# A change to a kernel

A Trainium2 kernel in Tile. Each change is traced through the code before it is run; then its result is given, and at the end why.

## The inputs

From the reference program:

~~~python
D_MODEL = 1024
BATCH = 1
SEQ = 256
DEPTH = 2
CHUNK = 64
N_MIXERS = 2
N_CONV_LAYERS = (DEPTH + 1) // 2
N_RET_LAYERS = DEPTH // 2
CONV_WIDTH = 31
RET_HEADS = 4
RET_QK_DIM = D_MODEL
RET_V_DIM = 2 * D_MODEL
RET_HEAD_QK = RET_QK_DIM // RET_HEADS
RET_HEAD_V = RET_V_DIM // RET_HEADS
ROPE_BASE = 10000.0
N_GROUPS = 4
EXPERTS_PER_GROUP = 8
N_EXPERTS = N_GROUPS * EXPERTS_PER_GROUP
TOP_K_IN_GROUP = 2
EXPERT_FF = D_MODEL // 2
DEEPNORM_ALPHA = (2.0 * DEPTH) ** 0.25
DEEPNORM_BETA = (8.0 * DEPTH) ** -0.25
LN_EPS = 1e-5
kernel_name = "hybrid_conv_retention_hmoe_deepnorm"
_drawn_inputs = setup_inputs
def setup_inputs(seed: int = 0) -> dict:
    key = jax.random.key(seed)
    ks = jax.random.split(key, 26)
    D, F = D_MODEL, EXPERT_FF
    nrm = jax.random.normal
    f32 = jnp.float32
    x = nrm(ks[0], (BATCH, SEQ, D), f32)
    offset = jax.random.randint(ks[1], (BATCH, 1), 0, 4096, dtype=jnp.int32)
    positions = (offset + jnp.arange(SEQ, dtype=jnp.int32)[None, :]).astype(jnp.int32)
    Lc, Lr = N_CONV_LAYERS, N_RET_LAYERS
    return {
        "x": x,
        "positions": positions,
        "conv_w_pw1": nrm(ks[2], (Lc, D, 2 * D), f32) * D ** -0.5,
        "conv_b_pw1": nrm(ks[3], (Lc, 2 * D), f32) * 0.02,
        "conv_w_dw": nrm(ks[4], (Lc, CONV_WIDTH, D), f32) * CONV_WIDTH ** -0.5,
        "conv_b_dw": nrm(ks[5], (Lc, D), f32) * 0.02,
        "conv_ln_g": 1.0 + 0.05 * nrm(ks[6], (Lc, D), f32),
        "conv_ln_b": nrm(ks[7], (Lc, D), f32) * 0.02,
        "conv_w_pw2": nrm(ks[8], (Lc, D, D), f32) * D ** -0.5 * DEEPNORM_BETA,
        "conv_b_pw2": nrm(ks[9], (Lc, D), f32) * 0.02,
        "ret_w_qkvg": nrm(ks[10], (Lr, D, 2 * RET_QK_DIM + 2 * RET_V_DIM), f32) * D ** -0.5,
        "ret_gn_g": 1.0 + 0.05 * nrm(ks[11], (Lr, RET_V_DIM), f32),
        "ret_gn_b": nrm(ks[12], (Lr, RET_V_DIM), f32) * 0.02,
        "ret_w_o": nrm(ks[13], (Lr, RET_V_DIM, D), f32) * RET_V_DIM ** -0.5 * DEEPNORM_BETA,
        "ln1_g": 1.0 + 0.05 * nrm(ks[14], (DEPTH, D), f32),
        "ln1_b": nrm(ks[15], (DEPTH, D), f32) * 0.02,
        "ln2_g": 1.0 + 0.05 * nrm(ks[16], (DEPTH, D), f32),
        "ln2_b": nrm(ks[17], (DEPTH, D), f32) * 0.02,
        "moe_w_grp": nrm(ks[18], (DEPTH, D, N_GROUPS), f32) * D ** -0.5,
        "moe_b_grp": nrm(ks[19], (DEPTH, N_GROUPS), f32) * 0.01,
        "moe_w_route": nrm(ks[20], (DEPTH, D, N_EXPERTS), f32) * D ** -0.5,
        "moe_b_route": nrm(ks[21], (DEPTH, N_EXPERTS), f32) * 0.01,
        "moe_w_gate": nrm(ks[22], (DEPTH, N_EXPERTS, D, F), f32) * D ** -0.5,
        "moe_w_up": nrm(ks[23], (DEPTH, N_EXPERTS, D, F), f32) * D ** -0.5,
        "moe_w_down": nrm(ks[24], (DEPTH, N_EXPERTS, F, D), f32) * F ** -0.5 * DEEPNORM_BETA,
    }
def setup_inputs(seed=0):
    import zlib
    import numpy as np
    out = dict(_drawn_inputs(seed))
    spreads = {}
    factors = {'conv_b_pw1': 5.773,
     'conv_b_dw': 4.317,
     'conv_ln_g': 3.234,
     'conv_ln_b': 6.319,
     'conv_b_pw2': 3.246,
     'ret_gn_g': 4.44,
     'ret_gn_b': 8.0,
     'moe_b_grp': 8.0,
     'moe_b_route': 6.7}
    for name, (base, spread) in spreads.items():
        noise = np.random.default_rng([zlib.crc32(name.encode()), seed]).standard_normal(out[name].shape)
        drawn = base * np.exp(spread * noise) if base else spread * noise
        out[name] = __import__('jax').numpy.asarray(drawn.astype(out[name].dtype))
    for name, factor in factors.items():
        out[name] = (out[name] * factor).astype(out[name].dtype)
    return out
~~~

## The kernel

This version passes the check below. Parts that the changes do not touch are left out, as marked.

~~~python
import math
from collections import deque
from contextlib import ExitStack
import concourse.bass as bass
import concourse.tile as tile
from concourse import mybir
from concourse.masks import make_identity
from concourse._compat import with_exitstack
F32 = mybir.dt.float32
F32R = mybir.dt.float32r
BF = mybir.dt.bfloat16
I32 = mybir.dt.int32
AF = mybir.ActivationFunctionType
OP = mybir.AluOpType
AX = mybir.AxisListType
P = 128
D = 1024
T = 256
KT = 8
DEPTH = 2
NE = 32
FF = 512
CAP = 64
CW = 31
NH = 4
VD = 2048
ALPHA = (2.0 * DEPTH) ** 0.25
EPS = 1e-5
RING = 10
T4 = 9
SPLIT = 4
WARM = [11, 8, 8, 10, 22, 3, 14, 2]
YB = 2
TAPS_PE = [2, 2, 2, 2, 2, 2, 2, 14]
TAPS_POOL = [11, 12, 11, 8, 12, 11, 12, 7]
NCC = 262
GT = 5
DG = 4
GATED_AT = 12
DKN = 384
class Weights:
    def __init__(self, nc, ringp, splitp, pieces):
        self.nc, self.ringp, self.splitp, self.pieces = nc, ringp, splitp, pieces
        self.loaded = 0
        self.tiles, self.parts = {}, {}
        self.order = [2 * i + j for i, (_, sp) in enumerate(pieces) if sp for j in range(2)]
        self.nsplit = 0
        self.nused = 0
        self.at = 0
        self.between = []
        self.stop = len(pieces)
    def load(self, n=1):
        for _ in range(n):
# ... lines 54 to 56 left out
            t = self.ringp.tile([P, 2048], F32, tag="ring", name=f"w{self.loaded}")
# ... lines 58 to 68 left out
    def ahead(self, n, pool=False):
        while self.nsplit - self.nused < n and self.nsplit < len(self.order):
            u = self.order[self.nsplit]
            i, j = divmod(u, 2)
            if i >= min(self.loaded, self.stop):
                return
            w = self.tiles[i][:, 2 * j:2 * j + 2]
            hi = self.splitp.tile([P, 2, 512], F32R, tag="hi", name=f"h{u}")
            lo = self.splitp.tile([P, 2, 512], F32R, tag="lo", name=f"l{u}")
            self.nc.scalar.activation(hi, w, AF.Copy)
            (self.nc.gpsimd if pool else self.nc.vector).tensor_tensor(lo, w, hi.bitcast(F32), op=OP.subtract)
            self.parts[u] = (hi, lo)
            self.nsplit += 1
            if j:
                self.tiles.pop(i)
                self.load()
    def half(self):
        u = self.order[self.nused]
        self.nused += 1
        self.at = u // 2 + 1
        return self.parts.pop(u)
    def take(self):
        i = self.at
        self.at += 1
        return self.tiles.pop(i)
def col_pieces(w, cols, rows, split):
    v = w.rearrange("(k p) f -> p k f", p=P)
    return [(v[:, 4 * r:4 * r + 4, 512 * c:512 * c + 512], split) for c, r in zip(cols, rows)]
@with_exitstack
def trunk(ctx, tc, a, out):
    nc = tc.nc
    ET = mybir.EngineType
    V, S, G, PE = nc.vector, nc.scalar, nc.gpsimd, nc.tensor
    ctx.enter_context(tc.manual_schedule(engines={ET.PE, ET.Activation, ET.DVE, ET.Pool}))
    consts = ctx.enter_context(tc.tile_pool(name="consts", bufs=1))
    ringp = ctx.enter_context(tc.tile_pool(name="ring", bufs=RING))
    splitp = ctx.enter_context(tc.tile_pool(name="split", bufs=SPLIT))
    small = ctx.enter_context(tc.tile_pool(name="small", bufs=2))
    handp = ctx.enter_context(tc.tile_pool(name="hand", bufs=4))
    psum = ctx.enter_context(tc.tile_pool(name="psum", bufs=2, space=bass.MemoryType.PSUM))
    def acc1(name):
        return psum.tile([P, 512], F32, tag="acc", name=name, bufs=4)
    def hand(name, dt):
        return handp.tile([P, 4, T], dt, tag="hd", name=name)
    def sm1(name, dt=F32):
        return psum.tile([P, 512], dt, tag="sm", name=name, bufs=4)
    pieces = []
    pw1 = a["conv_w_pw1"][0].rearrange("(k p) f -> p k f", p=P)
    for c in range(KT):
        pieces.append(([pw1[:, :, g * D + c * P:g * D + c * P + P] for g in (1, 0)], False))
    pieces += col_pieces(a["conv_w_pw2"][0], [0, 1, 0, 1], [0, 0, 1, 1], True)
    def moe_pieces(L):
        wg = a["moe_w_gate"][L].rearrange("e (p k) f -> e p k f", k=KT)
        wu = a["moe_w_up"][L].rearrange("e (p k) f -> e p k f", k=KT)
        wd = a["moe_w_down"][L].rearrange("e (p k) f -> e p k f", k=4)
        o = []
        for e in range(NE):
            for j in range(2):
                o.append((wg[e, :, 4 * j:4 * j + 4, :], True))
                o.append((wu[e, :, 4 * j:4 * j + 4, :], True))
                if 0 < e < NE - 1:
                    o.append((wd[e - 1, :, 2 * j:2 * j + 2, :], False))
        return o + [(wd[e, :, 2 * j:2 * j + 2, :], False) for e in (NE - 2, NE - 1) for j in range(2)]
    pieces += moe_pieces(0)
    ends = [len(pieces)]
    pieces += col_pieces(a["ret_w_qkvg"][0], [c for c in range(12) for _ in range(2)], [0, 1] * 12, True)
    pieces += col_pieces(a["ret_w_o"][0], [0, 1] * 4, [0, 0, 1, 1, 2, 2, 3, 3], True)
    pieces += moe_pieces(1)
    ends.append(len(pieces))
    W = Weights(nc, ringp, splitp, pieces)
    cur = consts.tile([P, 2, D], F32, name="cur")
    cstk = ExitStack()
    cp = cstk.enter_context(tc.tile_pool(name="conv", bufs=1))
    pt = cp.tile([P, KT, 36], F32, name="pt")
    S.dma_start(pt, a["conv_par"])
    xT = cp.tile([P, KT, T], F32, tag="xTt", name="xT")
    def load_x(q):
        nc.sync.dma_start(xT[:, 4 * q:4 * q + 4], a["xT"][:, 4 * q:4 * q + 4])
    load_x(0)
    W.between.append(lambda: load_x(1))
    W.load(3)
    for tt in range(2):
        nc.sync.dma_start(cur[:, tt], a["x"][0, tt * P:(tt + 1) * P, :])
    cc = consts.tile([P, NCC], F32, name="cc")
    nc.sync.dma_start(cc, a["cc"])
    wrt = consts.tile([P, DEPTH, KT, 36], F32, name="wrt")
    nc.sync.dma_start(wrt, a["router_w"])
    brt = consts.tile([1, DEPTH, 36], F32, name="brt")
# ... lines 157 to 159 left out
    slot = cc[:, 257:258]
# ... lines 161 to 163 left out
    onesb = consts.tile([P, P], BF, name="onesb")
    V.memset(onesb, 1.0)
    def warm(n):
        ps = sm1("warm").rearrange("p (a b) -> p a b", a=4)
        for _ in range(n):
            PE.matmul(ps, onesb, onesb[:, None, :].to_broadcast([P, 4, P]), start=True, stop=True)
    warm(WARM[0])
    ident = consts.tile([P, P], F32, name="ident")
    make_identity(nc, ident)
    identb = consts.tile([P, P], BF, name="identb")
    G.tensor_copy(identb, ident)
    onesf = consts.tile([P, P], F32, name="onesf")
    G.memset(onesf, 1.0)
    epsc = consts.tile([P, 1], F32, name="epsc")
    G.memset(epsc, EPS)
    hpi = consts.tile([P, 1], F32, name="hpi")
    G.memset(hpi, math.pi / 2)
    triub = consts.tile([P, P], BF, name="triub")
    cosT = consts.tile([P, T], F32, name="cosT")
    sinT = consts.tile([P, T], F32, name="sinT")
    def row_bcast(src, n):
        return bass.AP(tensor=src.tensor, offset=src.offset, ap=[[0, P], [1, n]])
    def load_ln(pool, which, L, tag="ln"):
        t = pool.tile([P, 2, D], F32, tag=tag, name=f"{which}{L}")
        nc.sync.dma_start(t[:, 0], row_bcast(a[which + "_g"][L], D))
        nc.sync.dma_start(t[:, 1], row_bcast(a[which + "_b"][L], D))
        return t[:, 0], t[:, 1]
    def layer_stats(tt, halves, name):
        st = small.tile([P, 2, 6], F32, tag="bst", name=name + "st")
        for n in range(2):
            V.bn_stats(st[:, n], halves[n])
        mv = small.tile([P, 2], F32, tag="mv", name=name + "mv")
        V.bn_aggr(mv, st)
        std = small.tile([P, 1], F32, tag="std", name=name + "sd")
        S.activation(std, mv[:, 1:2], AF.Sqrt, bias=epsc)
        return mv, std
    def layer_norm(tt, halves, g, b, st):
        mv, std = st
        r = small.tile([P, 1], F32, tag="rst", name=f"r{tt}")
        for n in range(2):
            hs = slice(n * 512, (n + 1) * 512)
            V.scalar_tensor_tensor(cur[:, tt, hs], halves[n], mv[:, 0:1], g[:, hs], op0=OP.subtract, op1=OP.mult)
            if n == 0:
                V.reciprocal(r, std)
        for n in range(2):
            hs = slice(n * 512, (n + 1) * 512)
            V.scalar_tensor_tensor(cur[:, tt, hs], cur[:, tt, hs], r, b[:, hs], op0=OP.mult, op1=OP.add)
    def preload(f):
        t = small.tile([P, 1], F32, tag="pre", name="pre")
        S.activation(t, epsc, f)
    def transposes(tt, evac):
        v = cur[:, tt].rearrange("t (k p) -> t k p", p=P)
        for q in range(2):
            ps = sm1(f"tr{tt}{q}").rearrange("p (a b) -> p a b", a=4)
            for k in range(4):
                PE.transpose(ps[:, k], v[:, q * 4 + k], ident)
            evac(ps, tt, q)
    def rotary_tables(rp):
        if True:
            big = rp.tile([P, 2, D], F32, tag="ln", name="rot")
# ... lines 224 to 232 left out
            def top(v, bits):
                m, ex = math.frexp(v)
                return math.ldexp(math.floor(m * 2.0 ** bits) / 2.0 ** bits, ex)
# ... lines 236 to 242 left out
            def rnd(o, i, m):
                nc.gpsimd.tensor_scalar(o, i, m, None, op0=OP.add)
                nc.gpsimd.tensor_scalar(o, o, m, None, op0=OP.subtract)
            def sub(part, c):
                nc.gpsimd.tensor_scalar(tmp, part, c, None, op0=OP.mult)
                nc.gpsimd.tensor_tensor(ang, ang, tmp, op=OP.subtract)
# ... lines 249 to 265 left out
            def finish():
                nc.scalar.activation(sinT, ang, AF.Sin)
                nc.scalar.activation(tmp, ang, AF.Abs)
                nc.scalar.activation(cosT, tmp, AF.Sin, bias=hpi, scale=-1.0)
            return finish
    mark = {}
    def conv(front):
        bp2 = cp.tile([P, D], F32, name="bp2")
        nc.sync.dma_start(bp2, row_bcast(a["conv_b_pw2"][0], D))
        lg, lb = load_ln(cp, "ln1", 0)
        h = cp.tile([P, KT, T + CW - 1], F32, tag="h", name="h")
        G.memset(h[:, :, 0:CW - 1], 0.0)
        cv = cp.tile([P, KT, T], F32, name="cv")
        shift = cp.tile([P, T], F32, name="shift")
        dgs, sums, gps, ws, sqs, pws = {}, {}, {}, {}, {}, {}
        stat = sm1("stat")
        def taps(c):
            a, b = TAPS_PE[c], TAPS_PE[c] + TAPS_POOL[c]
            return range(a), range(a, b), range(b, CW)
        def tap(c, k):
            return h[:, c, k:k + T], pt[:, c, k:k + 1]
        def diags(c):
            n = TAPS_PE[c]
            dgs[c] = cp.tile([P, n, P], F32, tag=f"dg{n}", bufs=DG if n < 6 else 1, name=f"dg{c}")
            for k in range(n):
                if c < DG or c == KT - 1:
                    V.tensor_scalar(dgs[c][:, k], ident, pt[:, c, k:k + 1], None, op0=OP.mult)
                else:
                    S.activation(dgs[c][:, k], ident, AF.Copy, scale=pt[:, c, k:k + 1])
        def pointwise(c):
            w = W.take()
            ps = sm1(f"pw1_{c}").rearrange("p (a b) -> p a b", a=2)
            for g in range(2):
                for kt in range(KT):
                    PE.matmul(ps[:, 1 - g], w[:, g, kt], xT[:, kt], start=kt == 0, stop=kt == KT - 1)
                    if g == 0 and kt == 5 and c:
                        pe_taps(c - 1)
            W.load()
            pws[c] = ps
        def sigmoid(c):
            sg = cp.tile([P, T], F32, tag="sg", name=f"sg{c}", bufs=2)
            S.activation(sg, pws[c][:, 1], AF.Sigmoid, bias=pt[:, c, 35:36])
            return sg
        def gated(c, sg):
            ps = pws.pop(c)
            V.scalar_tensor_tensor(h[:, c, CW - 1:], ps[:, 0], pt[:, c, 34:35], sg, op0=OP.add, op1=OP.mult)
        def pe_taps(c):
            sums[c] = (acc1(f"dwa{c}"), acc1(f"dwb{c}"))
            n = TAPS_PE[c]
            for k in range(n):
                PE.matmul(sums[c][0][:, :T], dgs[c][:, k], tap(c, k)[0], start=k == 0, stop=k == n - 1,
                          skip_group_check=True)
        def side_taps(c, lo, hi):
            for k in list(taps(c)[1])[lo:hi]:
                src, wk = tap(c, k)
                if c not in gps:
                    gps[c] = cp.tile([P, T], F32, tag="gp", name=f"gp{c}", bufs=2)
                    S.activation(gps[c], src, AF.Identity, bias=pt[:, c, 31:32], scale=wk)
                else:
                    t = cp.tile([P, T], F32, tag="gt", name=f"gt{c}_{k}", bufs=GT)
                    S.activation(t, src, AF.Copy, scale=wk)
                    G.tensor_tensor(gps[c], gps[c], t, op=OP.add)
        def main_taps(c, lo, hi):
            for i, k in list(enumerate(taps(c)[2]))[lo:hi]:
                src, wk = tap(c, k)
                o = sums[c][1 if i < 2 else 1 - i % 2][:, :T]
                if i:
                    V.scalar_tensor_tensor(o, src, wk, o, op0=OP.mult, op1=OP.add)
                elif c > 1:
                    V.scalar_tensor_tensor(o, src, wk, shift, op0=OP.mult, op1=OP.add)
                else:
                    V.tensor_scalar(o, src, wk, None, op0=OP.mult)
        def merge(c, part):
            V.tensor_tensor(cv[:, c], sums[c][1 - part][:, :T], cv[:, c] if part else gps[c], op=OP.add)
        def square(c):
            sqs[c] = cp.tile([P, T], F32, tag="sq", name=f"sq{c}", bufs=2)
            S.activation(sqs[c], cv[:, c], AF.Square)
        def stats(c):
            for tt in range(2):
                for i, src in enumerate((cv[:, c], sqs[c])):
                    at = tt * 2 + i
                    PE.matmul(stat[:, at:at + 1], src[:, tt * P:(tt + 1) * P], onesf[:, 0:1],
                              start=c == 0 and at == 0, stop=c == KT - 1, skip_group_check=True)
        def residual(tt):
            for n in range(2):
                PE.matmul(accs[tt][n], ident, cur[:, tt, n * 512:(n + 1) * 512], start=True, stop=False)
# ... lines 352 to 391 left out
        W.ahead(4, pool=True)
        accs = [[acc1(f"pw2_{tt}{n}") for n in range(2)] for tt in range(2)]
# ... lines 394 to 401 left out
        st = small.tile([P, 2, 2], F32, tag="cst", name="cst")
        V.tensor_scalar(st, stat[:, 0:4].rearrange("p (a b) -> p a b", a=2), 1.0 / D, None, op0=OP.mult)
        var = small.tile([P, 2, 2], F32, tag="cst", name="cvar")
# ... lines 405 to 410 left out
        dg = cp.tile([P, 2, 2, P], F32, name="dgs")
        rows = sm1("rows").rearrange("p (i t) -> p i t", i=2)
        for i in (1, 0):
            for tt in range(2):
                V.tensor_scalar(dg[:, i, tt], ident, st[:, tt, i:i + 1], None, op0=OP.mult)
                PE.matmul(rows[:, i, tt * P:(tt + 1) * P], onesf, dg[:, i, tt], start=True, stop=True)
        mr = cp.tile([P, T], F32, tag="sg", name="mr", bufs=2)
        S.activation(mr, rows[:, 0], AF.Copy)
        residual(1)
        sh = cp.tile([P, KT, T], F32R, tag="xTt", name="sh")
        sl = cp.tile([P, KT, T + CW - 1], F32R, tag="h", name="sl")[:, :, 0:T]
        def split(c):
            S.activation(sh[:, c], cv[:, c], AF.Copy)
            V.tensor_tensor(sl[:, c], cv[:, c], sh[:, c].bitcast(F32), op=OP.subtract)
        def scaled(c):
            V.tensor_tensor(cv[:, c], cv[:, c], rows[:, 1], op=OP.mult)
            (V if c < 2 else G).tensor_tensor(cv[:, c], cv[:, c], mr, op=OP.add)
        for c in range(3):
            scaled(c)
# ... lines 430 to 435 left out
        split(KT - 1)
        project(lambda kt: sh[:, kt], lambda kt: sl[:, kt], 2, accs)
        norms(accs, lg, lb, "lnc", front)
        cstk.close()
    def norms(accs, lg, lb, name, front, ahead=2):
        preload(AF.Sqrt)
        st = [layer_stats(0, accs[0], f"{name}0")]
        W.ahead(ahead, pool=True)
        layer_norm(0, accs[0], lg, lb, st[0])
        front(0)
        st.append(layer_stats(1, accs[1], f"{name}1"))
        layer_norm(1, accs[1], lg, lb, st[1])
        front(1)
    def halves(tt):
        return [cur[:, tt, n * 512:(n + 1) * 512] for n in range(2)]
    def project(sh, sl, nk, accs, before=None, fresh=None):
        def mm(w, kq, j, n, tts, ks):
            hi, lo = w
            for tt in tts:
                ts = slice(tt * P, (tt + 1) * P)
                o = accs[tt][n]
                for k in ks:
                    kt = kq * 4 + j * 2 + k
                    l = kt == nk * 4 - 1
                    PE.matmul(o, sh(kt)[:, ts], hi[:, k], start=tt == fresh and kt == 0, stop=False)
                    PE.matmul(o, sh(kt)[:, ts], lo[:, k], start=False, stop=False)
                    PE.matmul(o, sl(kt)[:, ts], hi[:, k], start=False, stop=l)
        both = range(2)
        for kq in range(nk):
            if before:
                before(kq)
            if kq == 0:
                w = [[W.half() for j in both] for n in both]
                for n in both:
                    mm(w[n][0], kq, 0, n, both, [0])
                mm(w[0][0], kq, 0, 0, both, [1])
                W.ahead(1)
                mm(w[0][1], kq, 1, 0, both, both)
                W.ahead(2)
                mm(w[1][0], kq, 0, 1, both, [1])
                W.ahead(3)
                mm(w[1][1], kq, 1, 1, both, both)
                W.ahead(4)
            elif kq < nk - 1:
                for n in both:
                    for j in both:
                        mm(W.half(), kq, j, n, both, both)
                        W.ahead(4)
            else:
                w = [[W.half() for j in both] for n in both]
                for tt in both:
                    for n in both:
                        for j in both:
                            mm(w[n][j], kq, j, n, [tt], both)
    def ret_front():
        x = [[hand(f"x{p}{q}", F32R) for q in range(2)] for p in "hl"]
        ps0 = {}
        def low(ps, tt, q):
            ts = slice(tt * P, (tt + 1) * P)
            V.tensor_tensor(x[1][q][:, :, ts], ps, x[0][q][:, :, ts].bitcast(F32), op=OP.subtract)
        def evac(ps, tt, q):
            S.activation(x[0][q][:, :, tt * P:(tt + 1) * P], ps, AF.Copy)
            if tt == 0:
                ps0[q] = ps
            else:
                low(ps0[q], 0, q)
                low(ps, tt, q)
        def front(tt):
            transposes(tt, evac)
            warm(WARM[6 + tt])
        mark["x"] = x
        return front
    def retention(front):
        x = mark["x"]
        def xh(kt):
            return x[0][kt // 4][:, kt % 4]
        def xl(kt):
            return x[1][kt // 4][:, kt % 4]
        with tc.tile_pool(name="ret", bufs=1) as rp:
            for tt in range(2):
                G.tensor_scalar(cur[:, tt], cur[:, tt], ALPHA, None, op0=OP.mult)
            def t4(name, dt=F32):
                return rp.tile([P, 2, 512], dt, tag="t4", bufs=T4, name=name)
            qk = [t4(f"qk{h}").rearrange("p a (b t) -> p (a b) t", t=T) for h in range(NH)]
            dms, gns, vv, gg, yh, yl = {}, {}, {}, {}, {}, {}
            def load_head(h):
                dms[h] = rp.tile([P, DKN], F32, tag="dm", name=f"dm{h}", bufs=2)
                nc.sync.dma_start(dms[h], a["decay"][h])
            def load_gn(h):
                gns[h] = rp.tile([P, 2, 512], F32, tag="gn", name=f"gn{h}", bufs=2)
                hs = slice(h * 512, (h + 1) * 512)
                nc.sync.dma_start(gns[h][:, 0], row_bcast(a["ret_gn_g"][0, hs], 512))
                nc.sync.dma_start(gns[h][:, 1], row_bcast(a["ret_gn_b"][0, hs], 512))
            def qk_chunk(c):
# ... lines 530 to 542 left out
                for i in range(2):
                    v, o = ps[i], qk[(c % 2) * 2 + i][:, c // 2 * 2:c // 2 * 2 + 2]
                    t1 = rp.tile([P, 2, T], F32, tag="on", bufs=2, name=f"ro{c}{i}")
# ... lines 546 to 549 left out
            def vg_half(ps, half):
                for j in range(2):
                    hi, lo = W.half()
                    for k in range(2):
                        kt = half * 4 + j * 2 + k
                        for tt in range(2):
                            ts = slice(tt * P, (tt + 1) * P)
                            PE.matmul(ps[tt], xh(kt)[:, ts], hi[:, k], start=kt == 0, stop=False)
                            PE.matmul(ps[tt], xh(kt)[:, ts], lo[:, k], start=False, stop=False)
                            PE.matmul(ps[tt], xl(kt)[:, ts], hi[:, k], start=False, stop=kt == KT - 1)
                    W.ahead(4)
            def scores(h):
                p = rp.tile([P, DKN], F32, tag="pT", name=f"pT{h}", bufs=2)
                ps = sm1(f"sc{h}")
                for jt in range(2):
                    js = slice(jt * P, (jt + 1) * P)
                    o = ps[:, 0:T] if jt == 0 else ps[:, T:T + P]
                    for d2 in range(2):
                        PE.matmul(o, qk[h][:, 2 + d2, js], qk[h][:, d2, jt * P:T], start=d2 == 0, stop=d2 == 1)
                V.tensor_tensor(p, ps[:, :DKN], dms[h], op=OP.mult)
                if h + 2 < NH:
                    load_head(h + 2)
                return p
            def attend(h, p):
                gg[h] = t4(f"gg{h}")
                for it in range(2):
# ... lines 576 to 579 left out
                    st = small.tile([P, 6], F32, tag="ost", name=f"ost{h}{it}")
                    V.bn_stats(st, po)
                    mv = small.tile([P, 2], F32, tag="mv", name=f"omv{h}{it}")
                    V.bn_aggr(mv, st)
                    std = small.tile([P, 1], F32, tag="std", name=f"osd{h}{it}")
# ... lines 585 to 587 left out
                    r = small.tile([P, 1], F32, tag="rst", name=f"or{h}{it}")
# ... lines 589 to 592 left out
            def gate(h, ps):
                for tt in range(2):
                    sg = rp.tile([P, 512], F32, tag="on", bufs=2, name=f"sg{h}{tt}")
                    S.activation(sg, ps[tt], AF.Silu)
                    V.tensor_tensor(gg[h][:, tt], gg[h][:, tt], sg, op=OP.mult)
            def y_tiles(h):
                yh[h], yl[h] = [t4(f"y{p}{h}", F32R).rearrange("p a (b t) -> p (a b) t", t=T) for p in "hl"]
                for tt in range(2):
                    ps = sm1(f"yt{h}{tt}").rearrange("p (a b) -> p a b", a=4)
                    for k in range(4):
                        PE.transpose(ps[:, k], gg[h][:, tt, k * P:(k + 1) * P], ident)
                    ts = slice(tt * P, (tt + 1) * P)
                    S.activation(yh[h][:, :, ts], ps, AF.Copy)
                    V.tensor_tensor(yl[h][:, :, ts], ps, yh[h][:, :, ts].bitcast(F32), op=OP.subtract)
# ... lines 607 to 612 left out
            for c in range(4, 12):
                ps = [acc1(f"vg{c}{tt}") for tt in range(2)]
                vg_half(ps, 0)
                if 0 <= c - 6 < NH:
# ... lines 617 to 622 left out
                if c < 8:
                    vv[c - 4] = t4(f"vv{c - 4}")
                    for tt in range(2):
                        S.activation(vv[c - 4][:, tt], ps[tt], AF.Copy)
                else:
                    gate(c - 8, ps)
            lg, lb = [hand(f"ln1{n}", F32).rearrange("p a t -> p (a t)") for n in "gb"]
            nc.sync.dma_start(lg, row_bcast(a["ln1_g"][1], D))
            nc.sync.dma_start(lb, row_bcast(a["ln1_b"][1], D))
            accs = [[acc1(f"wo_{tt}{n}") for n in range(2)] for tt in range(2)]
            for n in range(2):
                PE.matmul(accs[1][n], ident, cur[:, 1, n * 512:(n + 1) * 512], start=True, stop=False)
            def before(kq):
                if kq in (1, 2):
                    y_tiles(kq + 1)
            project(lambda kt: yh[kt // 4][:, kt % 4], lambda kt: yl[kt // 4][:, kt % 4], NH, accs, before, fresh=0)
            preload(AF.Sqrt)
            rows = halves(0)
            for n in range(2):
                V.tensor_tensor(rows[n], accs[0][n], rows[n], op=OP.add)
            norms([rows, accs[1]], lg, lb, "lnr", front)
    def moe_front(L):
        xT = [hand(f"xr{L}{q}", F32) for q in range(2)]
        lgp = sm1("lg")[:, 0:72].rearrange("p (a b) -> p a b", a=2)
        def evac(ps, tt, q):
            o = xT[q][:, :, tt * P:(tt + 1) * P]
            if tt and q:
                V.tensor_copy(o, ps)
            else:
                S.activation(o, ps, AF.Copy)
        def front(tt):
            PE.matmul(lgp[:, tt], onesf[0:1, :], brt[0:1, L], start=True, stop=False, skip_group_check=True)
            transposes(tt, evac)
            ts = slice(tt * P, (tt + 1) * P)
            for kt in range(KT):
                PE.matmul(lgp[:, tt], xT[kt // 4][:, kt % 4, ts], wrt[:, L, kt], start=False, stop=kt == KT - 1,
                          skip_group_check=True)
            warm(WARM[3 + tt])
        mark["lg"] = lgp
        return front
    def moe(L, next_front):
        lgp = mark["lg"]
        with tc.tile_pool(name=f"moe{L}", bufs=1) as mp:
            x1h = mp.tile([P, 2, KT, P], F32R, name="x1h")
            x1l = mp.tile([P, 2, KT, P], F32R, name="x1l")
            comb = mp.tile([P, 2, NE], F32, name="comb")
            posm = mp.tile([P, 2, NE], F32, name="posm")
            posT = mp.tile([NE, T], BF, name="posT")
            flag = mp.tile([1, 1], I32, name="flag")
            with tc.tile_pool(name=f"exp{L}", bufs=1) as ep, tc.tile_pool(name=f"route{L}", bufs=1) as rp:
                for tt in range(2):
                    v = cur[:, tt].rearrange("t (p k) -> t p k", k=KT)
                    hv = x1h[:, tt].rearrange("t k p -> t p k")
                    lv = x1l[:, tt].rearrange("t k p -> t p k")
                    S.activation(hv, v, AF.Copy)
                    G.tensor_tensor(lv, v, hv.bitcast(F32), op=OP.subtract)
                route(L, rp, lgp, comb, posm, posT, flag)
                fin = experts(L, ep, x1h, x1l, comb, posm, posT, flag, mp)
            lg, lb = mark["ln2"]
            norms(fin, lg, lb, f"lnm{L}", next_front(), 4)
    def route(L, rp, lgp, comb, posm, posT, flag):
        lg = lgp
        def t2(n, name):
            return rp.tile([P, 2, n], F32, name=name) if n > 1 else rp.tile([P, 2], F32, name=name)
        def bc(x, n):
            return x[:, :, None].to_broadcast([P, 2, n])
        def first_max(x, n, name, is_first=OP.is_equal):
            m = t2(1, name + "m")
            V.tensor_reduce(m, x, op=OP.max, axis=AX.X)
            eq = t2(n, name + "e")
            V.tensor_tensor(eq, x, bc(m, n), op=OP.is_equal)
            V.scalar_tensor_tensor(eq, eq, -64.0, iota[:, None, :n].to_broadcast([P, 2, n]), op0=OP.mult, op1=OP.add)
            f = t2(1, name + "f")
            V.tensor_reduce(f, eq, op=OP.min, axis=AX.X)
            V.tensor_tensor(eq, eq, bc(f, n), op=is_first)
            return m, eq
        gm, goh = first_max(lg[:, :, 0:4], 4, "g", OP.not_equal)
        me = t2(32, "me")
        V.scalar_tensor_tensor(me.rearrange("p t (g e) -> p t g e", g=4),
                               goh[:, :, :, None].to_broadcast([P, 2, 4, 8]), -1.0e30,
                               lg[:, :, 4:36].rearrange("p t (g e) -> p t g e", g=4), op0=OP.mult, op1=OP.add)
        gs = t2(4, "gs")
        V.tensor_tensor(gs, lg[:, :, 0:4], bc(gm, 4), op=OP.subtract)
        S.activation(gs, gs, AF.Exp)
        W.ahead(4, pool=True)
        m1, oh1 = first_max(me, 32, "a")
        V.scalar_tensor_tensor(me, oh1, -2.0e30, me, op0=OP.mult, op1=OP.add)
        m2, oh2 = first_max(me, 32, "b")
        mb = rp.tile([P, 2, NE], BF, name="maskb")
        V.tensor_tensor(mb, oh1, oh2, op=OP.add)
        mask = t2(32, "mask")
        V.tensor_tensor(mask, oh1, oh2, op=OP.add)
# ... lines 715 to 718 left out
        V.tensor_tensor(m2, m2, m1, op=OP.subtract)
        ex = t2(1, "ex")
        S.activation(ex, m2, AF.Exp)
        V.scalar_tensor_tensor(posm, pp, 1.0, mask, op0=OP.add, op1=OP.mult)
        def rest():
# ... lines 724 to 732 left out
            posb = rp.tile([P, 2, NE], BF, name="posb")
            V.tensor_copy(posb, posm)
            over = rp.tile([P, 2, NE], BF, name="over")
            V.tensor_scalar(over, posm, CAP + 1.0, None, op0=OP.is_ge)
            def turned():
                pt = sm1("posT", BF)
                for tt in range(2):
                    PE.transpose(pt[:NE, tt * P:(tt + 1) * P], posb[:, tt], identb)
                fp = sm1("flag")
                PE.matmul(fp[:1, 0:64], onesb[:, 0:1], over.rearrange("p a b -> p (a b)"), start=True, stop=True)
                V.tensor_copy(posT, pt[:NE, :T])
                ff = rp.tile([1, 1], F32, name="ff")
                V.tensor_reduce(ff, fp[:1, 0:64], op=OP.add, axis=AX.X)
                V.tensor_copy(flag, ff)
            return turned
        mark["rest"] = rest
    def experts(L, ep, x1h, x1l, comb, posm, posT, flag, mp):
        xg, gsl, hs, s0, ys, ohs, gus, wds = {}, {}, {}, {}, {}, {}, {}, {}
        def one_hots(pr):
            o = ep.tile([P, 2, 2, CAP], F32R, tag="oh", name=f"oh{pr}", bufs=2)
            V.tensor_tensor(o, iota1[:, None, None, :CAP].to_broadcast([P, 2, 2, CAP]),
                            posm[:, :, 2 * pr:2 * pr + 2, None].to_broadcast([P, 2, 2, CAP]), op=OP.is_equal)
            ohs[pr] = o
        def gather(pr):
            o = ohs[pr]
            x = ep.tile([P, KT, 2, 2 * CAP], F32R, tag="xg", name=f"xg{pr}", bufs=2)
            for q in range(4):
                ps = sm1(f"gp{pr}{q}").rearrange("p (k e h c) -> p k e h c", k=2, e=2, h=2)
                for k in range(2):
                    for h, src in enumerate((x1h, x1l)):
                        for tt in range(2):
                            PE.matmul(ps[:, k, :, h], src[:, tt, q * 2 + k], o[:, tt], start=tt == 0, stop=tt == 1)
                S.activation(x[:, q * 2:q * 2 + 2], ps.rearrange("p k e h c -> p k e (h c)"), AF.Copy)
            xg[pr] = x
        def slot_gates(pr):
            e, o = 2 * pr, ohs[pr]
            gp = sm1(f"gs{pr}")
            for j in range(2):
                for tt in range(2):
                    PE.matmul(gp[:CAP, j:j + 1], o[:, tt, j].bitcast(F32), comb[:, tt, e + j:e + j + 1],
                              start=tt == 0, stop=tt == 1)
            g = ep.tile([CAP, 2], F32, tag="gsl", name=f"gsl{pr}", bufs=2)
            V.tensor_copy(g, gp[:CAP, 0:2])
            gsl[pr] = g
        def gate_up(e, i):
            j, m = divmod(i, 2)
            if i == 0:
                gus[e] = [acc1(f"gu{e}{m}") for m in range(2)]
            for b in range(2):
                hi, lo = W.half()
                for k in range(2):
                    kt = j * 4 + b * 2 + k
                    l = xg[e // 2][:, kt, e % 2]
                    PE.matmul(gus[e][m], l, hi[:, k], start=kt == 0, stop=False)
                    PE.matmul(gus[e][m], l, lo[:, k], start=False, stop=kt == KT - 1)
                if i < 3 or b == 0:
                    W.ahead(4)
        def hidden(e):
            ps = gus.pop(e)
            gl = ep.tile([CAP, 2, 512], F32, tag="gl", name=f"gl{e}")
            gu = ep.tile([CAP, 2, 512], F32, tag="gus", name=f"gus{e}")
            for m in range(2):
                S.activation(gl[:, m], ps[m][CAP:P], AF.Copy)
                V.tensor_tensor(gu[:, m], ps[m][0:CAP], gl[:, m], op=OP.add)
            S.activation(gl[:, 0], gu[:, 0], AF.Silu)
            h = ep.tile([CAP, 4, P], F32, tag="h", name=f"h{e}", bufs=2)
            V.scalar_tensor_tensor(h.rearrange("s k p -> s p k"), gl[:, 0].rearrange("s (p k) -> s p k", k=4),
                                   gsl[e // 2][:, e % 2:e % 2 + 1], gu[:, 1].rearrange("s (p k) -> s p k", k=4),
                                   op0=OP.mult, op1=OP.mult)
            hs[e] = h
            W.ahead(4)
        def turn(e):
            h = hs[e]
            p = sm1(f"hT{e}")[:, 0:256].rearrange("p (k c) -> p k c", k=4)
            for k in range(4):
                PE.transpose(p[:, k], h[:, k], ident[:CAP, :CAP])
            hs[e] = ep.tile([P, 4, CAP], F32, tag="h32", name=f"h32{e}", bufs=2)
            S.activation(hs[e], p, AF.Copy)
        def down(e, kt):
            pr, j = e // 2, e % 2
            if j == 0 and kt == 0:
                ys[pr] = [acc1(f"y{pr}{n}") for n in range(2)]
            if kt % 2 == 0:
                wds[e] = W.take()
            for n in range(2):
                PE.matmul(ys[pr][n][j * CAP:(j + 1) * CAP], hs[e][:, kt], wds[e][:, kt % 2, n * 512:(n + 1) * 512],
                          start=kt == 0, stop=kt == 3)
            if kt % 2:
                W.load()
            if kt == 3:
                hs.pop(e)
        def spread(pr):
            sp = sm1(f"sp{pr}")
            for j in range(2):
                e = 2 * pr + j
                PE.matmul(sp[j * CAP:(j + 1) * CAP, :T], identb[:NE, e:e + 1].to_broadcast([NE, CAP]), posT,
                          start=True, stop=True)
            s = ep.tile([P, T], F32R, tag="s0", name=f"s0{pr}", bufs=2)
            V.tensor_scalar(s, sp[:, :T], slot, None, op0=OP.is_equal)
            yh, yl = [hand(f"y{p}{pr}", F32R).rearrange("p a t -> p (a t)").rearrange("p (n c) -> p n c", n=2) for p in "hl"]
            for n in range(2):
                S.activation(yh[:, n], ys[pr][n], AF.Copy)
                V.tensor_tensor(yl[:, n], ys[pr][n], yh[:, n].bitcast(F32), op=OP.subtract)
            s0[pr], ys[pr] = s, (yh, yl)
        def scatter(pr, fin=None):
            for tt in range(2):
                for n in range(2):
                    ps = fin[tt][n] if fin else sm1(f"sc{pr}{tt}{n}")
                    for i in range(2):
                        PE.matmul(ps, s0[pr][:, tt * P:(tt + 1) * P], ys[pr][i][:, n], start=not fin and i == 0,
                                  stop=i == 1)
                    if not fin:
                        o = halves(tt)[n]
                        V.tensor_tensor(o, ps, o, op=OP.add)
        W.stop = ends[L]
        one_hots(0)
        warm(WARM[5])
        gather(0)
        turned = mark["rest"]()
        one_hots(1)
        for e in range(NE):
            last = e == NE - 1
            gate_up(e, 0)
            if e == 0:
# ... lines 857 to 860 left out
            if e >= 2:
                down(e - 2, 3)
                if e % 2:
                    spread((e - 3) // 2)
            if e:
                turn(e - 1)
            gate_up(e, 1)
            if e and not last:
                down(e - 1, 0)
            gate_up(e, 2)
            if e % 2 and e >= 3:
                scatter((e - 3) // 2)
            if e and not last:
                down(e - 1, 1)
            gate_up(e, 3)
            hidden(e)
            if e and not last:
                down(e - 1, 2)
            if e % 2 == 0 and e + 2 < NE:
                pr = e // 2 + 1
                gather(pr)
                slot_gates(pr)
                if 2 * pr + 2 < NE:
                    one_hots(pr + 1)
            if L == 0 and e == 4:
                mark["rot"] = rotary_tables(mp)
            if L == 0 and e == 10:
                mark["rot"]()
            if e == 16:
                mark["ln2"] = load_ln(mp, "ln2", L)
        rv = nc.values_load(flag[0:1, 0:1], min_val=0, max_val=T * NE)
        big = ep.tile([P, 2048], F32, tag="xg", name="ovx", bufs=2)
        mid = [ep.tile([CAP, 1024], F32, tag=t, name="ov" + t) for t in ("gl", "gus")]
        row = ep.tile([P, T], F32, tag="s0", name="ovs", bufs=2)
        with tc.If(rv > 0):
            overflow(L, x1h, x1l, comb, posm, big, mid, row)
        fin = [[sm1(f"fin0{n}") for n in range(2)], [acc1(f"fin1{n}") for n in range(2)]]
        for tt in range(2):
            for n in range(2):
                PE.matmul(fin[tt][n], ident, halves(tt)[n], start=True, stop=False)
        for kt in range(4):
            down(NE - 2, kt)
        turn(NE - 1)
        for kt in range(4):
            down(NE - 1, kt)
        spread(NE // 2 - 1)
        W.stop = len(pieces)
        W.ahead(2, pool=True)
        scatter(NE // 2 - 1, fin)
        preload(AF.Sqrt)
        return fin
    def overflow(L, x1h, x1l, comb, posm, big, mid, row):
        wg = a["moe_w_gate"][L].rearrange("e (p k) f -> e p k f", k=KT)
        wu = a["moe_w_up"][L].rearrange("e (p k) f -> e p k f", k=KT)
        wd = a["moe_w_down"][L].rearrange("e (p k) f -> e p k f", k=4)
        x32 = [x1h.bitcast(F32), x1l.bitcast(F32)]
        with tc.For_i(0, NE) as e:
            es = bass.ds(e, 1)
            pe, ce = big[:, 1920:1922], big[:, 1922:1924]
            nc.vector.tensor_copy(pe, posm[:, :, es].rearrange("p a b -> p (a b)"))
            nc.vector.tensor_copy(ce, comb[:, :, es].rearrange("p a b -> p (a b)"))
            for r in range(1, T // CAP):
                o = big[:, 1536:1664].rearrange("p (a c) -> p a c", a=2)
                nc.vector.tensor_tensor(o, iota1[:, None, r * CAP:(r + 1) * CAP].to_broadcast([P, 2, CAP]),
                                        pe[:, :, None].to_broadcast([P, 2, CAP]), op=OP.is_equal)
                xg = big[:, 0:512].rearrange("p (k c) -> p k c", k=KT)
                ps = sm1(f"og{r}").rearrange("p (k c) -> p k c", k=KT)
                for kt in range(KT):
                    for i in range(4):
                        nc.tensor.matmul(ps[:, kt], x32[i // 2][:, i % 2, kt], o[:, i % 2], start=i == 0, stop=i == 3)
                nc.vector.tensor_copy(xg, ps)
                gp = sm1(f"ogs{r}")
                for tt in range(2):
                    nc.tensor.matmul(gp[:CAP, 0:1], o[:, tt], ce[:, tt:tt + 1], start=tt == 0, stop=tt == 1)
                g = big[:CAP, 1924:1925]
                nc.vector.tensor_copy(g, gp[:CAP, 0:1])
                pt = sm1(f"ot{r}")
                for tt in range(2):
                    nc.tensor.transpose(pt[:CAP, tt * P:(tt + 1) * P], o[:, tt], ident)
                s = row[:CAP]
                nc.vector.tensor_copy(s, pt[:CAP, :T])
                gu = [acc1(f"ogu{r}{m}") for m in range(2)]
                for m, wsrc in enumerate((wg, wu)):
                    for kt in range(KT):
                        w = big[:, 512 + kt % 2 * 512:1024 + kt % 2 * 512]
                        nc.sync.dma_start(w, wsrc[es, :, kt, :].rearrange("o p f -> (o p) f"))
                        nc.tensor.matmul(gu[m][:CAP], xg[:, kt], w, start=kt == 0, stop=kt == KT - 1)
                sg = mid[0][:, 0:512]
                nc.scalar.activation(sg, gu[0][:CAP], AF.Silu)
                h = mid[0][:, 512:1024].rearrange("s (k p) -> s k p", k=4)
                nc.vector.scalar_tensor_tensor(h.rearrange("s k p -> s p k"), sg.rearrange("s (p k) -> s p k", k=4), g,
                                               gu[1][:CAP].rearrange("s (p k) -> s p k", k=4),
                                               op0=OP.mult, op1=OP.mult)
                pt = sm1(f"oh{r}")[:, 0:256].rearrange("p (k c) -> p k c", k=4)
                for k in range(4):
                    nc.tensor.transpose(pt[:, k], h[:, k], ident[:CAP, :CAP])
                ht = big[:, 1664:1920].rearrange("p (k c) -> p k c", k=4)
                nc.vector.tensor_copy(ht, pt)
                y = [acc1(f"oy{r}{n}") for n in range(2)]
                for n in range(2):
                    for kt in range(4):
                        w = big[:, 512 + kt % 2 * 512:1024 + kt % 2 * 512]
                        nc.sync.dma_start(w, wd[es, :, kt, n * 512:(n + 1) * 512].rearrange("o p f -> (o p) f"))
                        nc.tensor.matmul(y[n][:CAP], ht[:, kt], w, start=kt == 0, stop=kt == 3)
                ysb = mid[1].rearrange("s (n c) -> s n c", n=2)
                for n in range(2):
                    nc.vector.tensor_copy(ysb[:, n], y[n][:CAP])
                for tt in range(2):
                    for n in range(2):
                        ps = sm1(f"os{r}{tt}{n}")
                        nc.tensor.matmul(ps, s[:, tt * P:(tt + 1) * P], ysb[:, n], start=True, stop=True)
                        c = cur[:, tt, n * 512:(n + 1) * 512]
                        nc.vector.tensor_tensor(c, ps, c, op=OP.add)
    def out_front():
        def front(tt):
            for n in range(2):
                nc.sync.dma_start(out[0, tt * P:(tt + 1) * P, n * 512:(n + 1) * 512], halves(tt)[n])
        return front
    conv(moe_front(0))
    moe(0, ret_front)
# ... lines 981 to 1011 left out
_INS = ["x", "positions", "conv_w_pw1", "conv_w_pw2", "conv_b_pw2", "ret_w_qkvg", "ret_gn_g", "ret_gn_b", "ret_w_o",
        "ln1_g", "ln1_b", "ln2_g", "ln2_b", "moe_w_gate", "moe_w_up", "moe_w_down"]
def kernel(**inputs):
# ... lines 1015 to 1019 left out
    for n, v in _layout(inputs).items():
# ... lines 1021 to 1023 left out
        aps[n] = nc.dram_tensor(f"in_{n}_dram", v.shape, mybir.dt.from_np(v.dtype), kind="ExternalInput").ap()
    out = nc.dram_tensor("out_0_dram", (1, T, D), F32, kind="ExternalOutput").ap()
# ... lines 1026 to 1030 left out
~~~

## The check

Each version is built for the chip and then run in the instruction-level simulator with its race detector on. The run must end, and the outputs must be finite and agree with the reference within bounds. A version can fail by a data race, a semaphore race, a deadlock, NaN or inf, wrong values, a read of memory that it has not written, or a refusal by the build. The simulator fills memory that was never written with NaN and refuses most reads of bytes that still belong to an earlier tile. Tile gives a tile its slot at its first write; tiles of one tag take their slots in the order in which the code first writes them, while other ready work may be reordered; a deadlock over slots is found when the kernel is built.

## Change 1, to the kernel above

~~~diff
--- before.py
+++ after.py
@@ -126,9 +126,9 @@
             for j in range(2):
                 o.append((wg[e, :, 4 * j:4 * j + 4, :], True))
                 o.append((wu[e, :, 4 * j:4 * j + 4, :], True))
-                if 0 < e < NE - 1:
+                if e:
                     o.append((wd[e - 1, :, 2 * j:2 * j + 2, :], False))
-        return o + [(wd[e, :, 2 * j:2 * j + 2, :], False) for e in (NE - 2, NE - 1) for j in range(2)]
+        return o + [(wd[NE - 1, :, 2 * j:2 * j + 2, :], False) for j in range(2)]
     pieces += moe_pieces(0)
     ends = [len(pieces)]
     pieces += col_pieces(a["ret_w_qkvg"][0], [c for c in range(12) for _ in range(2)], [0, 1] * 12, True)
@@ -437,12 +437,14 @@
         project(lambda kt: sh[:, kt], lambda kt: sl[:, kt], 2, accs)
         norms(accs, lg, lb, "lnc", front)
         cstk.close()
-    def norms(accs, lg, lb, name, front, ahead=2):
+    def norms(accs, lg, lb, name, front, ahead=2, late=()):
         preload(AF.Sqrt)
         st = [layer_stats(0, accs[0], f"{name}0")]
         W.ahead(ahead, pool=True)
         layer_norm(0, accs[0], lg, lb, st[0])
         front(0)
+        for f in late:
+            f()
         st.append(layer_stats(1, accs[1], f"{name}1"))
         layer_norm(1, accs[1], lg, lb, st[1])
         front(1)
@@ -636,7 +638,6 @@
                 if kq in (1, 2):
                     y_tiles(kq + 1)
             project(lambda kt: yh[kt // 4][:, kt % 4], lambda kt: yl[kt // 4][:, kt % 4], NH, accs, before, fresh=0)
-            preload(AF.Sqrt)
             rows = halves(0)
             for n in range(2):
                 V.tensor_tensor(rows[n], accs[0][n], rows[n], op=OP.add)
@@ -679,7 +680,7 @@
                 route(L, rp, lgp, comb, posm, posT, flag)
                 fin = experts(L, ep, x1h, x1l, comb, posm, posT, flag, mp)
             lg, lb = mark["ln2"]
-            norms(fin, lg, lb, f"lnm{L}", next_front(), 4)
+            norms([fin, halves(1)], lg, lb, f"lnm{L}", next_front(), 4, mark["late"])
     def route(L, rp, lgp, comb, posm, posT, flag):
         lg = lgp
         def t2(n, name):
@@ -834,16 +835,21 @@
                 S.activation(yh[:, n], ys[pr][n], AF.Copy)
                 V.tensor_tensor(yl[:, n], ys[pr][n], yh[:, n].bitcast(F32), op=OP.subtract)
             s0[pr], ys[pr] = s, (yh, yl)
-        def scatter(pr, fin=None):
+        def scatter(pr, fin=None, last=False):
             for tt in range(2):
                 for n in range(2):
-                    ps = fin[tt][n] if fin else sm1(f"sc{pr}{tt}{n}")
+                    on = fin and tt == 0
+                    ps = fin[n] if on else sm1(f"sc{pr}{tt}{n}")
                     for i in range(2):
-                        PE.matmul(ps, s0[pr][:, tt * P:(tt + 1) * P], ys[pr][i][:, n], start=not fin and i == 0,
-                                  stop=i == 1)
-                    if not fin:
-                        o = halves(tt)[n]
+                        PE.matmul(ps, s0[pr][:, tt * P:(tt + 1) * P], ys[pr][i][:, n], start=not on and i == 0,
+                                  stop=i == 1 and (last or not on))
+                    o = halves(tt)[n]
+                    if last and tt:
+                        late.append(lambda o=o, ps=ps: V.tensor_tensor(o, ps, o, op=OP.add))
+                    elif not on:
                         V.tensor_tensor(o, ps, o, op=OP.add)
+        late = []
+        mark["late"] = late
         W.stop = ends[L]
         one_hots(0)
         warm(WARM[5])
@@ -865,16 +871,28 @@
             if e:
                 turn(e - 1)
             gate_up(e, 1)
-            if e and not last:
+            if last:
+                rv = nc.values_load(flag[0:1, 0:1], min_val=0, max_val=T * NE)
+                big = ep.tile([P, 2048], F32, tag="xg", name="ovx", bufs=2)
+                mid = [ep.tile([CAP, 1024], F32, tag=t, name="ov" + t) for t in ("gl", "gus")]
+                row = ep.tile([P, T], F32, tag="s0", name="ovs", bufs=2)
+                pair = [acc1(f"ov{n}") for n in range(2)]
+                with tc.If(rv > 0):
+                    overflow(L, x1h, x1l, comb, posm, big, mid, row, pair)
+                fin = [sm1(f"fin{n}") for n in range(2)]
+                for n in range(2):
+                    PE.matmul(fin[n], ident, halves(0)[n], start=True, stop=False)
+                scatter((e - 3) // 2, fin)
+            if e:
                 down(e - 1, 0)
             gate_up(e, 2)
-            if e % 2 and e >= 3:
+            if e % 2 and e >= 3 and not last:
                 scatter((e - 3) // 2)
-            if e and not last:
+            if e:
                 down(e - 1, 1)
             gate_up(e, 3)
             hidden(e)
-            if e and not last:
+            if e:
                 down(e - 1, 2)
             if e % 2 == 0 and e + 2 < NE:
                 pr = e // 2 + 1
@@ -888,28 +906,15 @@
                 mark["rot"]()
             if e == 16:
                 mark["ln2"] = load_ln(mp, "ln2", L)
-        rv = nc.values_load(flag[0:1, 0:1], min_val=0, max_val=T * NE)
-        big = ep.tile([P, 2048], F32, tag="xg", name="ovx", bufs=2)
-        mid = [ep.tile([CAP, 1024], F32, tag=t, name="ov" + t) for t in ("gl", "gus")]
-        row = ep.tile([P, T], F32, tag="s0", name="ovs", bufs=2)
-        with tc.If(rv > 0):
-            overflow(L, x1h, x1l, comb, posm, big, mid, row)
-        fin = [[sm1(f"fin0{n}") for n in range(2)], [acc1(f"fin1{n}") for n in range(2)]]
-        for tt in range(2):
-            for n in range(2):
-                PE.matmul(fin[tt][n], ident, halves(tt)[n], start=True, stop=False)
-        for kt in range(4):
-            down(NE - 2, kt)
+        down(NE - 2, 3)
         turn(NE - 1)
         for kt in range(4):
             down(NE - 1, kt)
         spread(NE // 2 - 1)
+        scatter(NE // 2 - 1, fin, True)
         W.stop = len(pieces)
-        W.ahead(2, pool=True)
-        scatter(NE // 2 - 1, fin)
-        preload(AF.Sqrt)
         return fin
-    def overflow(L, x1h, x1l, comb, posm, big, mid, row):
+    def overflow(L, x1h, x1l, comb, posm, big, mid, row, pair):
         wg = a["moe_w_gate"][L].rearrange("e (p k) f -> e p k f", k=KT)
         wu = a["moe_w_up"][L].rearrange("e (p k) f -> e p k f", k=KT)
         wd = a["moe_w_down"][L].rearrange("e (p k) f -> e p k f", k=4)
@@ -939,7 +944,7 @@
                     nc.tensor.transpose(pt[:CAP, tt * P:(tt + 1) * P], o[:, tt], ident)
                 s = row[:CAP]
                 nc.vector.tensor_copy(s, pt[:CAP, :T])
-                gu = [acc1(f"ogu{r}{m}") for m in range(2)]
+                gu = pair
                 for m, wsrc in enumerate((wg, wu)):
                     for kt in range(KT):
                         w = big[:, 512 + kt % 2 * 512:1024 + kt % 2 * 512]
@@ -956,7 +961,7 @@
                     nc.tensor.transpose(pt[:, k], h[:, k], ident[:CAP, :CAP])
                 ht = big[:, 1664:1920].rearrange("p (k c) -> p k c", k=4)
                 nc.vector.tensor_copy(ht, pt)
-                y = [acc1(f"oy{r}{n}") for n in range(2)]
+                y = pair
                 for n in range(2):
                     for kt in range(4):
                         w = big[:, 512 + kt % 2 * 512:1024 + kt % 2 * 512]
~~~

### Trace

**Step 1. The hunks in order.**
- `moe_pieces`: `wd[e - 1]` is interleaved for e = 31 too; the tail holds only `wd[31]`.
- `norms`: a new `late` list of calls, run after `front(0)`.
- `retention`: one `preload(AF.Sqrt)` goes.
- `moe`: `norms` gets `[fin, halves(1)]` and `mark["late"]`.
- `scatter`: only tt = 0 accumulates in `fin` (tag `sm`); tt = 1 goes through a temporary `sm` bank; with `last` its add is deferred.
- Loop at e = 31: flag load, `big`/`mid`/`row`/`pair`, the `If`, `fin` seeding and `scatter(14, fin)` move between `gate_up(31,1)` and `down(30,0)`.
- Tail: `down(30,3)`, `turn(31)`, `down(31,*)`, `spread(15)`, `scatter(15, fin, True)`; `W.ahead(2)` and a preload go.
- `overflow`: `gu` and `y` both become `pair` (tag `acc`).

**Step 2. Does the weight order still match its use?** Old count of down pieces: 30·2 + 4 = 64. New: 31·2 + 2 = 64, so `ends` is unchanged. First trip, e = 0: no down piece, and no `take`. Middle, e = 5: gate j0, up j0, wd4 j0, gate j1, up j1, wd4 j1. `gate_up(5,1)` leaves `self.at = u // 2 + 1` on wd4 j0, which `down(4,0)` takes; `gate_up(5,3)` leaves it on wd4 j1 for `down(4,2)`. Last, e = 31: `down(30,0)` takes wd30 j0, `down(30,2)` takes wd30 j1, and `down(30,3)` takes nothing, since only `kt % 2 == 0` takes. Then `at` stands on wd31 j0, and j1 follows. Every `take` meets its piece.

**Step 3. Can the ring or the splits stall?** `W.load()` follows the split of a popped tile, or the odd `down` step after its matmuls, so each load's slot is freed by earlier code. The removed `W.ahead(2, pool=True)` came after `W.stop = len(pieces)`; `norms` still calls `W.ahead(4, pool=True)` with that stop set, so the next layer has split halves before its first `half()`. For L = 1 `order` is exhausted and the call does nothing.

**Step 4. The four `acc` slots around e = 31.** `ys[14]` holds two from e = 29. `gate_up(31,0)` first writes `gus[31][0]`; `spread(14)` reads `ys[14]` for the last time; `gate_up(31,1)` first writes `gus[31][1]`. Then `pair` takes the two banks of `ys[14]`, and `ys[15]` at `down(30,0)` takes the banks that `pair` gives back. Live peak: 2 + 2 = 4. `gus[31]` stays open across the `If`, but `first_mm` clears only its own bank's bits, as the Trainium skill's PSUM page states, and `pair` lies in other banks. `gate_up(31,2)` therefore still accumulates on kept bits.

**Step 5. Is sharing `pair` between `gu` and `y` safe?** `gu[0]` is read by the Silu and `gu[1]` by the `scalar_tensor_tensor` into `h`; `y` needs `ht`, made from `h` by transposes and a copy. The first `y` write comes after both reads through that data chain. `ysb[:, n]` copies `y` before the next r's `start=kt == 0` overwrites it; Tile records that tile's write-after-read. Trips r = 1, 2, 3 use the same order, and each pass begins its groups anew. If the branch is skipped, nobody outside reads `pair`.

**Step 6. Do the moved scratch tiles hit live ones?** `big` has tag `xg`, bufs 2: `xg[15]` is still needed by `gate_up(31,2)`, while `xg[14]` had its last read at e = 29. `big` is the next tile and gets the latter's slot; both are 8192 bytes per partition. `mid` uses `gl` and `gus`, bufs 1: `hidden(30)` has finished with them in program order, and `hidden(31)` writes its own after the `If`. `row` uses `s0`: `s0[13]` was last read by `scatter(13)` at e = 29, and `s0[14]` keeps its slot until `scatter(14, fin)`. The three rotations close.

**Step 7. The sums.** `fin[n]` starts with `ident` times `halves(0)` after overflow and after `scatter(13)`'s adds. `scatter(14, fin)`: tt = 0 has `start=False, stop=False`; tt = 1 has `on` false, so start at i = 0, stop at i = 1 and an immediate add to `halves(1)`. `scatter(15, fin, True)`: tt = 0 closes at i = 1; tt = 1 appends a lambda with `o` and `ps` bound as defaults. `late` is assigned before the first `scatter` call. Pairs 0 to 13 reach `cur` with `fin=None`, where `not on` is true. Each pair is counted once on both halves. `rest`, partly left out, stays where it was.

**Step 8. The four `sm` slots at the end.** After seeding: `fin0`, `fin1`, then `sc14_10`, `sc14_11`, read at once. `hT31` and `sp15` are read promptly. `scatter(15)` takes two for tt = 1, and all four are held: fin0, fin1, sc15_10, sc15_11. Question: does `front(0)` starve? For L = 0 it is `ret_front`, whose printed body transposes first. `layer_norm(0)` has read both `fin` banks before the transposes of `cur[:, 0]` can run, so tr00 and tr01 take them.

**Step 9. `warm(WARM[6])`, 14 matmuls, needs a third bank.** tr00 and tr01 are kept in `ps0` until `front(1)`, and sc15_10/11 await the late adds, which the code writes after `warm`. So `warm` on PE waits for an add on VectorE. Does the add wait for `warm`? It needs `ps`, produced by earlier PE matmuls, and `halves(1)`; VectorE has nothing from `front(0)` ahead of it, as tt = 0 evacuates with `S.activation` only. No cycle: the vector adds can go first and free two banks. `front(1)` then has one for `warm` and one spare, and `warm`'s returns, for tr10 and tr11. For L = 1, `out_front` issues only DMAs.

**Step 10. The late adds against their neighbours.** `f()` precedes `layer_stats(1, halves(1))`, so `bn_stats` reads the completed row; the Trainium skill's VectorE page warns that a same-engine read-after-write needs a semaphore, and Tile records this dependency on `cur`. Operands are one PSUM and one SBUF tensor, legal for VectorE. `layer_norm(1)` then works elementwise in place on equal patterns. `ep` is closed by then, but the lambdas hold only `psum` and `cur`.

**Step 11. `hand` and the preload.** y14 and y15 fill four slots; x tiles are first written at evacuation, after `scatter`'s matmuls free them in turn. The removed `preload` in `retention` is repeated first thing in `norms`, and its tile has no reader.

**Step 12. Weighing.** No fault was found. The riskiest new access is `warm`'s bank, which only later-written vector adds release; `for f in late: f()` closes it. The forecast is that the version builds, runs to the end and agrees; the remaining doubt is how the builder treats that slot wait and `pair` first written inside the loop.

Verdict before the run: it passes the check (chance of passing: 82 in 100).

### Result

The version passed the check.

## Why change 1 passed

A near version deadlocked:

~~~text
DeadlockException: Deadlock detected!
Tile ogu10_5848 (needed by I-5790, BassTileConditionalBlock from kernel.py::879) is waiting for a slot of tag 'acc' of pool 'psum' (bufs=4); only 2 of that tag's slots are held (by gu310_5712, gu311_5713), but this control-flow block can't start until as many are free as its body uses.
Tile w210_6186 (needed by I-6187, InstDMACopy from kernel.py::66) is waiting for a slot of tag 'ring' of pool 'ring' (bufs=10); all of that tag's slots are held by w198_5559, w201_5628, w202_5632, w203_5657, w204_5677, w205_5681, w206_5708, w207_5730, w208_5734, w209_5770.
[cut]
~~~

From that version to this one:

~~~diff
--- before.py
+++ after.py
@@ -877,6 +877,7 @@
                 mid = [ep.tile([CAP, 1024], F32, tag=t, name="ov" + t) for t in ("gl", "gus")]
                 row = ep.tile([P, T], F32, tag="s0", name="ovs", bufs=2)
+                pair = [acc1(f"ov{n}") for n in range(2)]
                 with tc.If(rv > 0):
-                    overflow(L, x1h, x1l, comb, posm, big, mid, row)
+                    overflow(L, x1h, x1l, comb, posm, big, mid, row, pair)
                 fin = [sm1(f"fin{n}") for n in range(2)]
                 for n in range(2):
@@ -914,5 +915,5 @@
         W.stop = len(pieces)
         return fin
-    def overflow(L, x1h, x1l, comb, posm, big, mid, row):
+    def overflow(L, x1h, x1l, comb, posm, big, mid, row, pair):
         wg = a["moe_w_gate"][L].rearrange("e (p k) f -> e p k f", k=KT)
         wu = a["moe_w_up"][L].rearrange("e (p k) f -> e p k f", k=KT)
@@ -944,5 +945,5 @@
                 s = row[:CAP]
                 nc.vector.tensor_copy(s, pt[:CAP, :T])
-                gu = [acc1(f"ogu{r}{m}") for m in range(2)]
+                gu = pair
                 for m, wsrc in enumerate((wg, wu)):
                     for kt in range(KT):
@@ -961,5 +962,5 @@
                 ht = big[:, 1664:1920].rearrange("p (k c) -> p k c", k=4)
                 nc.vector.tensor_copy(ht, pt)
-                y = [acc1(f"oy{r}{n}") for n in range(2)]
+                y = pair
                 for n in range(2):
                     for kt in range(4):
~~~

The place nearest to breaking is the `acc` tag (four slots) at `with tc.If(rv > 0):`, now inside trip e = 31. `gate_up(31,0)` and `gate_up(31,1)` have opened both `gus[31]` tiles. They are freed only by `hidden(31)`, written after the block, so two slots are held while the block waits.

The near version created `ogu…` and `oy…` tiles inside `overflow`. The message gives the deciding rule: the block "can't start until as many are free as its body uses", with only `gu310_5712` and `gu311_5713` held. Two were therefore free and the body's need was higher, likely all four. The block waits for `gus[31]` to end, and `gus[31]` ends only after the block. The `ring` line is likely a consequence.

`pair = [acc1(f"ov{n}") for n in range(2)]` stands outside the block and serves as both `gu` and `y`, so 2 + 2 = 4 fits. Sharing is sound: `gu` is read into `sg` and `h`, and `y` needs `ht`, which comes from `h`.

In the kernel before the change the block stood after the loop, where `hidden(31)` had already released `gus[31]` and no `ys[15]` was open.

On a chip. No chip run of this version is shown, and a pass in the simulator leaves that open.

The trace in hindsight. The verdict was right. Step 4 decided it: `gus[31]` two plus `pair` two is "2 + 2 = 4". Step 5 showed why one pair can serve both roles. Missing is the rule that a block reserves its slots at entry, shown by the message; the same question for the four `sm` slots was not asked, and the pass settles it for the build. Step 12 called `warm`'s bank the riskiest, where the near run points at `acc` across the block. The pass settles its doubts about that slot wait and about `pair` first written in the loop. Step 7 left `rest`, partly omitted, unjudged.

To carry over. When a conditional block moves to a point where tiles of a tag that its body does not use stay open across it, add those tiles to the slots of that tag that the block's body uses, and compare the sum with `bufs`.
